# A change to a kernel

A Trainium2 kernel in Tile. Each change is traced through the code before it is run; then its result is given, and at the end why.

## The inputs

From the reference program:

~~~python
D_MODEL = 1024
BATCH = 1
SEQ = 256
DEPTH = 2
HEAD_DIM = 64
A_HEADS = 8
A_KV_HEADS = 2
B_GROUPS = ((128, 1), (512, 4), (2048, 16))
B_HEADS_PER_GROUP = 4
B_HEADS = len(B_GROUPS) * B_HEADS_PER_GROUP
GRID_W = 64
ROPE_THETA = 10000.0
Q_BLOCK = 128
N_EXPERTS = 16
N_GROUPS = 4
EXPERTS_PER_GROUP = N_EXPERTS // N_GROUPS
TOP_K = 2
D_EXPERT = 256
LN_EPS = 1e-5
RMS_EPS = 1e-6
DN_ALPHA = (2.0 * DEPTH) ** 0.25
DN_BETA = (8.0 * DEPTH) ** -0.25
A_Q = A_HEADS * HEAD_DIM
A_KV = A_KV_HEADS * HEAD_DIM
B_W = B_HEADS * HEAD_DIM
B_OUT = B_HEADS_PER_GROUP * HEAD_DIM
N_IN = A_Q + 2 * A_KV + 3 * B_W + 2 * D_MODEL
IN_SPLITS = (A_Q, A_Q + A_KV, A_Q + 2 * A_KV, A_Q + 2 * A_KV + B_W,
             A_Q + 2 * A_KV + 2 * B_W, A_Q + 2 * A_KV + 3 * B_W)
N_MEM = 256
N_BRANCH = 4
BRANCH_WIDTH = D_MODEL // N_BRANCH
IN_WIDTH = 9 * BRANCH_WIDTH
RET_HEADS = BRANCH_WIDTH // HEAD_DIM
RET_CHUNK = 128
POOL_WINDOWS = (2, 4, 8, 16)
POOL_GROUPS = len(POOL_WINDOWS)
def setup_inputs(seed=0):
    out = dict(first_inputs(seed))
    for name, value in second_inputs(seed + 1).items():
        if name != "x":
            out[name + "_2"] = value
    return out
def setup_inputs(seed=0):
    import zlib
    import numpy as np
    out = dict(_drawn_inputs(seed))
    spreads = {}
    factors = {'b_ada': 2.77,
     'q_norm_g': 8.0,
     'k_norm_g': 8.0,
     'norm_mem_g_2': 8.0,
     'ret_norm_g_2': 6.711,
     'pool_scale_2': 4.303,
     'na_q_norm_g_2': 8.0,
     'na_k_norm_g_2': 8.0,
     'na_rpb_2': 64.0,
     'mem_q_norm_g_2': 8.0,
     'mem_k_norm_g_2': 8.0,
     'norm_ffn_g_2': 2.978}
    for name, (base, spread) in spreads.items():
        noise = np.random.default_rng([zlib.crc32(name.encode()), seed]).standard_normal(out[name].shape)
        drawn = base * np.exp(spread * noise) if base else spread * noise
        out[name] = __import__('jax').numpy.asarray(drawn.astype(out[name].dtype))
    for name, factor in factors.items():
        out[name] = (out[name] * factor).astype(out[name].dtype)
    return out
~~~

## The kernel

This version passes the check below. Parts that the changes do not touch are left out, as marked.

~~~python
import math
from contextlib import ExitStack
import numpy as np
import concourse.bass as bass
import concourse.tile as tile
from concourse import mybir
F = mybir.dt.float32
R = mybir.dt.float32r
I32 = mybir.dt.int32
AF = mybir.ActivationFunctionType
OP = mybir.AluOpType
AX = mybir.AxisListType
DEPTH = 2
D = 1024
S = 256
NE = 16
FF = 2816
ALPHA = (2.0 * DEPTH) ** 0.25
LN_EPS = 1e-5
RMS_EPS = 1e-6
SLOPES = [2.0 ** (-8.0 * (h + 1) / 12) for h in range(12)]
NB8, NRAW, NHI, NLO, NT2 = 10, 4, 3, 3, 6
CV_C = 0
CV_BADA = 8
CV_MIX = CV_BADA + 96
CV_MEM = CV_MIX + 16
CV_FFN = CV_MEM + 16
CV_PSC = CV_FFN + 16
CV_RET = CV_PSC + 4
CV_NAQ = CV_RET + 4
CV_NAK = CV_NAQ + 2
CV_MQ = CV_NAK + 2
CV_MK = CV_MQ + 2
CV_N = CV_MK + 2
class Net:
    def __init__(self, tc, a, out, ctx, dbg=None):
        self.tc, self.nc, self.a, self.out = tc, tc.nc, a, out
        self.dbg_hook = dbg
        P = lambda name, bufs, **k: ctx.enter_context(tc.tile_pool(name=name, bufs=bufs, **k))
        self.const = P("const", 1)
        self.big = P("big", NB8)
        self.wr = P("wr", NRAW)
        self.wh = P("wh", NHI)
        self.wl = P("wl", NLO)
        self.sm = P("sm", 1)
        self.ps = P("ps", 1, space=bass.MemoryType.PSUM)
    def b8(self, shape, dt=F, name="b8"):
        return self.big.tile(shape, dt, name=name, tag="b8")
    def t2(self, shape, dt=F, name="t2"):
        return self.sm.tile(shape, dt, name=name, tag="t2", bufs=NT2)
    def small(self, shape, name, bufs=2, dt=F):
        return self.sm.tile(shape, dt, name=name, tag=name, bufs=bufs)
    def acc(self, name="acc"):
        return self.ps.tile([128, 512], F, name=name, tag="acc", bufs=4)
    def tp(self, name="tp"):
        return self.ps.tile([128, 512], F, name=name, tag="tp", bufs=2)
    def sb(self, name="sb"):
        return self.ps.tile([128, 512], F, name=name, tag="sb", bufs=2)
    def dbg(self, name, ap):
        if self.dbg_hook:
            self.dbg_hook(self, name, ap)
    def raw(self, pieces, shape):
        r = self.wr.tile(shape, F, name="wraw", tag="wraw")
        for sl, ap in pieces:
            self.nc.sync.dma_start(sl(r), ap)
        return r
    def split(self, pieces, shape):
        r = self.raw(pieces, shape)
        h = self.wh.tile(shape, R, name="whi", tag="whi")
        l = self.wl.tile(shape, R, name="wlo", tag="wlo")
        self.nc.scalar.copy(h, r)
        self.nc.vector.tensor_sub(l, r, h.bitcast(F))
        return h, l
    @staticmethod
    def rows(w, k0, nk, c0, nc_):
        ld = w.shape[1]
        return bass.AP(tensor=w.tensor, offset=w.offset + k0 * 128 * ld + c0,
                       ap=[[ld, 128], [128 * ld, nk], [1, nc_]])
    def wblk(self, w, k0, nk, c0, ncol):
        return self.split([(lambda t: t, self.rows(w, k0, nk, c0, ncol))], [128, nk, ncol])
    def mm3(self, ps, l, r, first, last):
        mm = self.nc.tensor.matmul
        mm(ps, l[0], r[0], start=first, stop=False)
        mm(ps, l[0], r[1], start=False, stop=False)
        mm(ps, l[1], r[0], start=False, stop=last)
    def rstd(self, var, n, eps, scale=1.0):
        nc = self.nc
        v = self.small([128, 16], "rs_v", 3)
        r = self.small([128, 16], "rs_r", 4)
        nc.vector.tensor_scalar(v[:, :n], var, scale, eps, op0=OP.mult, op1=OP.add)
        nc.gpsimd.tensor_tensor(r[:, :n], v[:, :n], self.mhalf[:, :n], op=OP.pow)
        return r[:, :n]
    def ln_stats(self, x):
        nc = self.nc
        st = self.small([128, 2, 6], "ln_st", 3)
        mv = self.small([128, 2], "ln_mv", 4)
        for k in range(2):
            nc.vector.bn_stats(st[:, k], x[:, k * 512:(k + 1) * 512])
        nc.vector.bn_aggr(mv, st)
        return mv[:, 0:1], self.rstd(mv[:, 1:2], 1, LN_EPS)
    def head_rstd(self, x, nh):
        nc = self.nc
        sq = self.t2([128, 512], name="sq")
        ss = self.small([128, 16], "ssq", 3)
        nc.scalar.activation(sq[:, :nh * 64], x, AF.Square)
        nc.vector.tensor_reduce(ss[:, :nh], sq[:, :nh * 64].rearrange("p (h d) -> p h d", d=64),
                                axis=AX.X, op=OP.add)
        return self.rstd(ss[:, :nh], nh, RMS_EPS, 1.0 / 64)
    def to_fm(self, z, scale=None, shift=None):
        nc = self.nc
        hi = self.b8([128, 8, 256], R, name="fm_hi")
        lo = self.b8([128, 8, 256], R, name="fm_lo")
        for b in range(4):
            p = self.tp()
            for i in range(2):
                for t in range(2):
                    f = 2 * b + i
                    nc.tensor.transpose(p[:, i * 256 + t * 128:i * 256 + (t + 1) * 128],
                                        z[:, t, f * 128:(f + 1) * 128], self.ident)
            fs = slice(2 * b, 2 * b + 2)
            if shift is None:
                for i in range(2):
                    f = 2 * b + i
                    nc.scalar.activation(hi[:, f], p[:, i * 256:(i + 1) * 256], AF.Copy,
                                         scale=scale[:, f:f + 1])
                for i in range(2):
                    f = 2 * b + i
                    nc.vector.scalar_tensor_tensor(lo[:, f], p[:, i * 256:(i + 1) * 256],
                                                   scale[:, f:f + 1], hi[:, f].bitcast(F),
                                                   op0=OP.mult, op1=OP.subtract)
            else:
                v = self.t2([128, 2, 256], name="fmv")
                for i in range(2):
                    f = 2 * b + i
                    nc.scalar.activation(v[:, i], p[:, i * 256:(i + 1) * 256], AF.Identity,
                                         scale=scale[:, f:f + 1], bias=shift[:, f:f + 1])
                nc.vector.tensor_copy(hi[:, fs], v)
                nc.vector.tensor_sub(lo[:, fs], v, hi[:, fs].bitcast(F))
        return hi, lo
    def proj_tm(self, x, w, c0, ncol, tok=2):
        nk = w.shape[0] // 128
        kb = 2048 // ncol
        banks = [self.acc() for _ in range(tok)]
        for k0 in range(0, nk, kb):
            n = min(kb, nk - k0)
            h, l = self.wblk(w, k0, n, c0, ncol)
            self._tm(banks, x, (h, l), k0, n, ncol, k0 == 0, k0 + n == nk)
        return banks
    def _tm(self, banks, x, hl, k0, n, ncol, first, last):
        for t, ps in enumerate(banks):
            ts = slice(t * 128, (t + 1) * 128)
            for k in range(n):
                f = k0 + k
                self.mm3(ps[:, :ncol], (x[0][:, f, ts], x[1][:, f, ts]), (hl[0][:, k], hl[1][:, k]),
                         first and k == 0, last and k == n - 1)
    def fm_bank(self, x, hl, col0, nk, nfeat=2, kf=0):
        ps = self.acc()
        for i in range(nfeat):
            cs = slice(col0 + i * 128, col0 + (i + 1) * 128)
            for k in range(nk):
                self.mm3(ps[:, i * 256:(i + 1) * 256], (hl[0][:, k, cs], hl[1][:, k, cs]),
                         (x[0][:, kf + k], x[1][:, kf + k]), k == 0, k == nk - 1)
        return ps
    def softmax2(self, s, n=2, w=256, inplace=False):
# ... lines 165 to 175 left out
        return p
    def split_to(self, hi, lo, ps, scale=None):
        nc = self.nc
        if scale is None:
            nc.scalar.copy(hi, ps)
            nc.vector.tensor_sub(lo, ps, hi.bitcast(F))
        else:
            nc.scalar.activation(hi, ps, AF.Copy, scale=scale)
            nc.vector.scalar_tensor_tensor(lo, ps, scale, hi.bitcast(F), op0=OP.mult, op1=OP.subtract)
    def setup(self):
        nc, a = self.nc, self.a
        C = lambda shape, name, dt=F: self.const.tile(shape, dt, name=name)
        self.cv = C([128, CV_N], "cv")
        self.ident = C([128, 128], "ident")
        self.x = self.b8([128, 2, D], name="x")
        nc.sync.dma_start(self.cv, a["cv"])
        nc.sync.dma_start(self.x, a["x"].rearrange("b (t p) d -> p (b t) d", p=128))
        nc.sync.dma_start(self.ident, a["k_ident"])
        self.iota = C([128, 128], "iota")
        self.tril = C([128, 128], "tril")
        self.gsel = C([128, 4, 4, 2], "gsel")
        nc.gpsimd.dma_start(self.iota, a["k_iota"])
        nc.gpsimd.dma_start(self.tril, a["k_tril"])
        nc.gpsimd.dma_start(self.gsel, a["k_gsel"])
        self.ones = C([128, 128], "ones")
        nc.vector.memset(self.ones, 1.0)
        self.mhalf = C([128, 16], "mhalf")
        nc.vector.memset(self.mhalf, -0.5)
        self.cond = C([128, 8], "cond")
        nc.scalar.activation(self.cond, self.cv[:, CV_C:CV_C + 8], AF.Silu)
        self.wrt = C([128, 8, NE], "wrt")
        nc.gpsimd.dma_start(self.wrt, self.rows(a["w_router"], 0, 8, 0, NE))
        self.rbias = C([128, NE], "rbias")
        nc.gpsimd.dma_start(self.rbias, bass.AP(tensor=a["router_bias"].tensor, offset=0,
                                                ap=[[0, 128], [1, NE]]))
    def ada_piece(self, l, pc):
        nc = self.nc
        w = self.a["w_ada"][l]
        acc = self.b8([128, 2048], name="ada_acc")
        for k in range(8):
            r = self.raw([(lambda t: t, bass.AP(tensor=w.tensor, offset=w.offset + k * 128 * 6 * D + pc * 2048,
                                                ap=[[6 * D, 128], [1, 2048]]))], [128, 2048])
            if k == 0:
                nc.vector.tensor_scalar_mul(acc, r, self.cond[:, 0:1])
            else:
                nc.vector.scalar_tensor_tensor(acc, r, self.cond[:, k:k + 1], acc, op0=OP.mult, op1=OP.add)
        return acc
    def ada_cols(self, l, acc, off, j, plus, name):
        nc = self.nc
        ps = self.tp()
        for f in range(8):
            nc.tensor.matmul(ps[:, f:f + 1], acc[:, off + f * 128:off + (f + 1) * 128],
                             self.ones[:, 0:1], start=True, stop=True)
        m = self.small([128, 8], name, 2)
        bc = CV_BADA + 48 * l + 8 * j
        nc.vector.scalar_tensor_tensor(m, ps[:, :8], float(plus), self.cv[:, bc:bc + 8],
                                       op0=OP.add, op1=OP.add)
        return m
    def ada_row(self, l, acc, off, j, scale):
        nc = self.nc
        row = self.small([128, D], "grow", 1)
        for h in range(2):
            bt = self.t2([1, 512], name="brow")
            c0 = l * 6 * D + j * D + h * 512
            nc.gpsimd.dma_start(bt, bass.AP(tensor=self.a["b_ada"].tensor, offset=c0, ap=[[512, 1], [1, 512]]))
            ps = self.tp()
            nc.tensor.matmul(ps, self.ones, acc[:, off + h * 512:off + (h + 1) * 512], start=True, stop=False)
            nc.tensor.matmul(ps, self.ones[0:1, :], bt, start=False, stop=True)
            nc.scalar.activation(row[:, h * 512:(h + 1) * 512], ps, AF.Copy, scale=float(scale))
        return row
    def bcast_row(self, dst, src, off, n):
        self.nc.gpsimd.dma_start(dst, bass.AP(tensor=src.tensor, offset=src.offset + off, ap=[[0, 128], [1, n]]))
# ... lines 248 to 261 left out
        sh2 = self.ada_cols(l, a1, 1024, 3, 0, "sh2")
        a2 = self.ada_piece(l, 2)
        sc2 = self.ada_cols(l, a2, 0, 4, 1, "sc2")
        banks = self.tm_out(self.mrg, a["w_out"][l], 8)
# ... lines 266 to 276 left out
        xb = self.b8([128, 2, D], name="xb")
        for t in range(2):
            nc.scalar.activation(xb[:, t], xm[:, t], AF.Copy, scale=float(ALPHA))
        g2 = self.ada_row(l, a2, 1024, 5, 1.0)
        banks = self.moe(l, z2, sc2, sh2, xb, g2)
# ... lines 282 to 288 left out
    def tm_out(self, x, w, nk, kb=2):
        banks = [[self.acc() for _ in range(2)] for _ in range(2)]
        for k0 in range(0, nk, kb):
# ... lines 292 to 300 left out
        return banks
    def residual(self, banks, x, g, alpha):
        nc = self.nc
        y = self.b8([128, 2, D], name="y")
# ... lines 305 to 315 left out
    def post_ln(self, y, lnr, xo):
        nc = self.nc
        for t in range(2):
            mu, rs = self.ln_stats(y[:, t])
            nc.vector.scalar_tensor_tensor(y[:, t], y[:, t], mu, lnr[:, 0], op0=OP.subtract, op1=OP.mult)
            nc.vector.scalar_tensor_tensor(xo[:, t], y[:, t], rs, lnr[:, 1], op0=OP.mult, op1=OP.add)
    def mixer(self, l, hT):
# ... lines 323 to 341 left out
        qaT = self.sm.tile([128, 4, 256], F, name="qaT", tag="s4a", bufs=1)
        kaT = self.sm.tile([128, 256], F, name="kaT", tag="kaT", bufs=1)
        qrs = []
        krs = []
        for t in range(2):
            nc.scalar.copy(va[:, t], kva[t][:, 128:256])
            for which, src, nh in ((0, qa[t][:, :512], 8), (1, kva[t][:, :128], 2)):
# ... lines 349 to 353 left out
                A = self.t2([128, nh, 64], name="ropeA")
                B = self.t2([128, nh, 32, 2], name="ropeB")
# ... lines 356 to 413 left out
        for dst, c0, sc in ((qdT, 768, 0.125), (kdT, 1536, 1.0)):
# ... lines 415 to 419 left out
        for c0, n in ((0, 512), (512, 256)):
# ... lines 421 to 425 left out
        ob = self.sm.tile([128, 2, 2, 256], R, name="ob", tag="s4b", bufs=1)
        for jp in range(2):
            o = None
            for js in range(2):
# ... lines 430 to 432 left out
                for t in range(2):
                    sb = self.sm.tile([128, 3, 256], F, name="sbias", tag="p3", bufs=2)
# ... lines 435 to 469 left out
        for b in range(2):
# ... lines 471 to 476 left out
            for i in range(2):
                ps = self.fm_bank((oa[:, 0], oa[:, 1]), hl, i * 256, 4)
                fs = slice(4 * b + 2 * i, 4 * b + 2 * i + 2)
                nc.vector.scalar_tensor_tensor(mr[:, fs], gt[0][:, fs], 1.0, ps.rearrange("p (f w) -> p f w", f=2),
                                               op0=OP.add, op1=OP.mult)
        mh = self.b8([128, 8, 256], R, name="mrg_hi")
        ml = self.b8([128, 8, 256], R, name="mrg_lo")
        hl = self.wblk(a["w_branch_b"][l], 0, 2, 0, 1024)
        for b in range(4):
            ps = self.fm_bank((ob[:, 0], ob[:, 1]), hl, b * 256, 2)
            fs = slice(2 * b, 2 * b + 2)
            m = self.t2([128, 2, 256], name="m2")
            nc.vector.scalar_tensor_tensor(m, gt[1][:, fs], 1.0, ps.rearrange("p (f w) -> p f w", f=2),
                                           op0=OP.add, op1=OP.mult)
            nc.vector.tensor_add(m, m, mr[:, fs])
            nc.scalar.copy(mh[:, fs], m)
            nc.vector.tensor_sub(ml[:, fs], m, mh[:, fs].bitcast(F))
        self.mrg = ((lambda f: mh[:, f]), (lambda f: ml[:, f]))
    def moe(self, l, z, sc2, sh2, xb, g2):
        nc, a, tc = self.nc, self.a, self.tc
        wr = self.small([128, 8, NE], "wr2", 1)
        for f in range(8):
            nc.gpsimd.tensor_scalar_mul(wr[:, f], self.wrt[:, f], sc2[:, f:f + 1])
        ps = self.tp()
        for f in range(8):
            nc.tensor.matmul(ps[:, :NE], sh2[:, f:f + 1].to_broadcast([128, 128]), self.wrt[:, f],
                             start=(f == 0), stop=(f == 7))
        br = self.small([128, NE], "br", 1)
        nc.vector.tensor_copy(br, ps[:, :NE])
        zT = self.b8([128, 8, 256], name="zT")
        for b in range(4):
            p = self.tp()
            for i in range(2):
                for t in range(2):
                    f = 2 * b + i
                    nc.tensor.transpose(p[:, i * 256 + t * 128:i * 256 + (t + 1) * 128],
                                        z[:, t, f * 128:(f + 1) * 128], self.ident)
            nc.scalar.copy(zT[:, 2 * b:2 * b + 2], p)
        lg = self.small([128, 2, NE], "lg", 1)
        ps = self.sb()
        for t in range(2):
            for f in range(8):
# ... lines 519 to 541 left out
        mem = self.small([128, 2, 4], "mem", 2)
        gm = self.small([128, 2], "gm2", 1)
        eq = self.small([128, 2, 4], "eq", 1)
        nc.vector.tensor_reduce(gm, gs, axis=AX.X, op=OP.max)
        nc.vector.tensor_tensor(eq, gs, gm[:, :, None].to_broadcast([128, 2, 4]), op=OP.is_equal)
        io4 = self.iota[:, 0:4]
        nc.vector.scalar_tensor_tensor(eq, eq, -8.0, io4[:, None, :].to_broadcast([128, 2, 4]),
                                       op0=OP.mult, op1=OP.add)
        nc.vector.tensor_reduce(gm, eq, axis=AX.X, op=OP.min)
        nc.vector.tensor_scalar_add(gm, gm, 8.0)
        nc.vector.tensor_tensor(mem, io4[:, None, :].to_broadcast([128, 2, 4]),
                                gm[:, :, None].to_broadcast([128, 2, 4]), op=OP.is_equal)
        gtt = self.small([128, 8, 4, 4], "gtt", 1)
        eqt = self.small([128, 8, 4, 4], "eqt", 1)
        so = sel[:, :, None, :].to_broadcast([128, 8, 4, 4])
        se = sel[:, :, :, None].to_broadcast([128, 8, 4, 4])
        nc.vector.tensor_tensor(gtt, so, se, op=OP.is_gt)
        nc.vector.tensor_tensor(eqt, so, se, op=OP.is_equal)
        nc.vector.tensor_mul(eqt, eqt, self.gsel[:, :, :, 0][:, None].to_broadcast([128, 8, 4, 4]))
        nc.vector.tensor_add(gtt, gtt, eqt)
        rk = self.small([128, 8, 4], "rk", 1)
        nc.vector.tensor_reduce(rk, gtt, axis=AX.X, op=OP.add)
        ch = self.small([128, 8, 4], "ch", 1)
        nc.vector.scalar_tensor_tensor(ch, rk, 1.5, mem.rearrange("p t g -> p (t g)")[:, :, None].to_broadcast([128, 8, 4]),
                                       op0=OP.is_lt, op1=OP.mult)
        nc.vector.tensor_mul(ch, ch, sg.rearrange("p t (g e) -> p (t g) e", e=4))
        cs = self.small([128, 2], "cs", 1)
        nc.vector.tensor_reduce(cs, ch.rearrange("p (t g) e -> p t (g e)", t=2), axis=AX.X, op=OP.add)
        rc = self.small([128, 2], "rc", 1)
        nc.vector.reciprocal(rc, cs)
        cw = self.small([128, 2, NE], "cw", 1)
        nc.vector.tensor_tensor(cw, ch.rearrange("p (t g) e -> p t (g e)", t=2),
                                rc[:, :, None].to_broadcast([128, 2, NE]), op=OP.mult)
        ps = self.sb()
        nc.tensor.matmul(ps[:, 0:4], self.tril, mem[:, 0], start=True, stop=True)
        nc.tensor.matmul(ps[:, 4:8], self.ones, mem[:, 0], start=True, stop=False)
        nc.tensor.matmul(ps[:, 4:8], self.tril, mem[:, 1], start=False, stop=True)
        nc.tensor.matmul(ps[:, 8:12], self.ones, mem[:, 0], start=True, stop=False)
        nc.tensor.matmul(ps[:, 8:12], self.ones, mem[:, 1], start=False, stop=True)
        pos = self.small([128, 2, 4], "pos", 2)
        nc.vector.scalar_tensor_tensor(pos, mem, -4096.0, ps[:, 0:8].rearrange("p (t g) -> p t g", t=2),
                                       op0=OP.mult, op1=OP.add)
        nc.vector.tensor_scalar_add(pos, pos, 4096.0)
        mx = self.small([128, 1], "mx", 1)
        nc.vector.tensor_reduce(mx, ps[:, 8:12], axis=AX.X, op=OP.max)
        ov = self.small([128, 1], "ov", 2, I32)
        nc.vector.tensor_scalar(ov, mx, 128.5, None, op0=OP.is_gt)
        zh = self.b8([128, 2, D], R, name="zh")
        zl = self.b8([128, 2, D], R, name="zl")
        for t in range(2):
            nc.scalar.copy(zh[:, t], z[:, t])
            nc.vector.tensor_sub(zl[:, t], z[:, t], zh[:, t].bitcast(F))
        banks = self.moe_pass(l, pos, zh, zl, sc2, sh2, cw)
        self.ov = ov
        return banks
    def expert(self, l, e, hx, cws, y, first, last):
        nc, a = self.nc, self.a
        wg, wu, wd = a["w_exp_gate"][l][e], a["w_exp_up"][l][e], a["w_exp_down"][l][e]
        ps = self.acc()
        for k0 in range(0, 8, 4):
            h, lo = self.split([((lambda t: t[:, :, 0:256]), self.rows(wg, k0, 4, 0, 256)),
                                ((lambda t: t[:, :, 256:512]), self.rows(wu, k0, 4, 0, 256))], [128, 4, 512])
            for k in range(4):
                f = k0 + k
                self.mm3(ps, (hx[0](f), hx[1](f)), (h[:, k], lo[:, k]), f == 0, f == 7)
        h, lo = self.wblk(wd, 0, 2, 0, 1024)
        si = self.t2([128, 256], name="si")
        nc.scalar.activation(si, ps[:, 0:256], AF.Silu)
        ac = self.t2([128, 256], name="ac")
        nc.vector.scalar_tensor_tensor(ac, si, cws, ps[:, 256:512], op0=OP.mult, op1=OP.mult)
        p = self.tp()
        for c in range(2):
            nc.tensor.transpose(p[:, c * 128:(c + 1) * 128], ac[:, c * 128:(c + 1) * 128], self.ident)
        at = self.small([128, 2, 2, 128], "at", 2, R)
        self.split_to(at[:, 0], at[:, 1], p[:, :256].rearrange("p (c s) -> p c s", c=2))
        for c in range(2):
            for hf in range(2):
                hs = slice(hf * 512, (hf + 1) * 512)
                self.mm3(y[hf], (at[:, 0, c], at[:, 1, c]), (h[:, c, hs], lo[:, c, hs]),
                         first and c == 0, last and c == 1)
    def moe_pass(self, l, pos, zh, zl, sc2, sh2, cw):
        nc = self.nc
        dd = self.b8([128, 2, 4, 128], R, name="dd")
        for g in range(4):
            for t in range(2):
                nc.vector.tensor_scalar(dd[:, t, g], self.iota, pos[:, t, g:g + 1], None, op0=OP.is_equal)
        hh = [self.b8([128, 4, 512], R, name="hgh") for _ in range(2)]
        hl = [self.b8([128, 4, 512], R, name="hgl") for _ in range(2)]
        for f in range(8):
            ps = self.acc()
            fs = slice(f * 128, (f + 1) * 128)
            n = 0
            for zz in (zh, zl):
                for t in range(2):
                    nc.tensor.matmul(ps, zz[:, t, fs], dd[:, t].rearrange("p g s -> p (g s)"),
                                     start=(n == 0), stop=(n == 3))
                    n += 1
            v = self.t2([128, 512], name="hv")
            nc.scalar.activation(v, ps, AF.Identity, scale=sc2[:, f:f + 1], bias=sh2[:, f:f + 1])
            nc.scalar.copy(hh[f // 4][:, f % 4], v)
            nc.vector.tensor_sub(hl[f // 4][:, f % 4], v, hh[f // 4][:, f % 4].bitcast(F))
        dT = self.b8([128, 4, 256], R, name="dT")
        for gg in range(2):
            p = self.tp()
            for i in range(2):
                for t in range(2):
                    nc.tensor.transpose(p[:, i * 256 + t * 128:i * 256 + (t + 1) * 128],
                                        dd[:, t, 2 * gg + i].bitcast(F), self.ident)
            nc.vector.tensor_copy(dT[:, 2 * gg:2 * gg + 2], p)
        ps = self.tp()
        for g in range(4):
            for t in range(2):
                nc.tensor.matmul(ps[:, g * 4:(g + 1) * 4], dd[:, t, g].bitcast(F), cw[:, t, g * 4:(g + 1) * 4],
                                 start=(t == 0), stop=(t == 1))
        cws = self.small([128, NE], "cws", 1)
        nc.vector.tensor_copy(cws, ps[:, :NE])
        ys = []
        for g in range(4):
            y = [self.sb(), self.sb()]
            gs = slice(g * 128, (g + 1) * 128)
            hx = ((lambda f: hh[f // 4][:, f % 4, gs]), (lambda f: hl[f // 4][:, f % 4, gs]))
            for i in range(4):
                e = 4 * g + i
                self.expert(l, e, hx, cws[:, e:e + 1], y, i == 0, i == 3)
            yy = self.b8([128, 2, 1024], R, name="yy")
            for hf in range(2):
                hs = slice(hf * 512, (hf + 1) * 512)
                self.split_to(yy[:, 0, hs], yy[:, 1, hs], y[hf])
            ys.append(yy)
        banks = [[self.acc() for _ in range(2)] for _ in range(2)]
        for t in range(2):
            for hf in range(2):
                n = 0
                for g in range(4):
                    for i in range(2):
                        nc.tensor.matmul(banks[t][hf], dT[:, g, t * 128:(t + 1) * 128],
                                         ys[g][:, i, hf * 512:(hf + 1) * 512], start=(n == 0), stop=(n == 7))
                        n += 1
        return banks
    def rms_z(self, x):
        nc = self.nc
        z = self.b8([128, 2, D], name="zr")
        for t in range(2):
            ss = self.small([128, 1], "rms_ss", 3)
            nc.scalar.activation(z[:, t], x[:, t], AF.Square, accum_out=ss)
            rs = self.rstd(ss, 1, RMS_EPS, 1.0 / D)
            nc.vector.tensor_scalar_mul(z[:, t], x[:, t], rs)
        return z
    def mem_kv(self, l):
        nc, a = self.nc, self.a
        m = self.b8([128, 2, D], name="mem")
        nc.gpsimd.dma_start(m, a["mem_2"].rearrange("b (t p) d -> p (b t) d", p=128))
        z = self.rms_z(m)
        mT = self.to_fm(z, self.cv[:, CV_MEM + 8 * l:CV_MEM + 8 * l + 8])
        bk = self.proj_tm(mT, a["w_mem_kv_2"][l], 0, 512)
        mkv = self.sm.tile([128, 2, 2, 256], F, name="mkv", tag="s4b", bufs=1)
        mkT, mv = mkv[:, 0], mkv[:, 1]
        p = self.tp()
        for t in range(2):
            nc.scalar.copy(mv[:, t], bk[t][:, 256:512])
            rs = self.head_rstd(bk[t][:, :256], 4)
            n = self.t2([128, 4, 64], name="mkn")
            nc.vector.tensor_mul(n, bk[t][:, :256].rearrange("p (h d) -> p h d", d=64),
                                 rs[:, :, None].to_broadcast([128, 4, 64]))
            nf = n.rearrange("p h d -> p (h d)")
            for c in range(2):
                nc.tensor.transpose(p[:, c * 256 + t * 128:c * 256 + (t + 1) * 128],
                                    nf[:, c * 128:(c + 1) * 128], self.ident)
        nc.scalar.activation(mkT, p.rearrange("p (c w) -> p c w", c=2), AF.Copy,
                             scale=self.cv[:, CV_MK + l:CV_MK + l + 1])
        return mkT, mv
    def decay(self, l):
        nc = self.nc
        x = self.small([128, 8], "dec_x", 1)
        for i, nm in enumerate(("ret_decay_fwd_2", "ret_decay_bwd_2")):
            self.bcast_row(x[:, 4 * i:4 * i + 4], self.a[nm][l], 0, 4)
        u = self.small([128, 8], "dec_u", 1)
        s = self.small([128, 8], "dec_s", 1)
        q = self.small([128, 8], "dec_q", 1)
        p = self.small([128, 8], "dec_p", 1)
        nc.vector.scalar_tensor_tensor(u, x, -1.0, x, op0=OP.mult, op1=OP.min)
        nc.scalar.activation(u, u, AF.Exp)
        nc.vector.tensor_scalar_add(s, u, 2.0)
# ... lines 725 to 737 left out
        for h in range(4):
            m = self.t2([128, 2, 256], name="dexp")
            nc.vector.tensor_scalar_mul(m, dt[:, 0], lg[:, h:h + 1])
            nc.vector.scalar_tensor_tensor(m, dt[:, 1], lg[:, 4 + h:5 + h], m, op0=OP.mult, op1=OP.add)
            nc.scalar.activation(dec[:, h], m, AF.Exp)
        return dec
    def heads_fm(self, srcs, nh, outs):
        nc = self.nc
        ns = []
        for t in range(2):
            rs = self.head_rstd(srcs[t], nh)
            n = self.t2([128, nh, 64], name="hn")
            nc.vector.tensor_mul(n, srcs[t].rearrange("p (h d) -> p h d", d=64),
                                 rs[:, :, None].to_broadcast([128, nh, 64]))
            ns.append(n.rearrange("p h d -> p (h d)"))
        for i, (dst, gain) in enumerate(outs):
            p = self.tp()
            for c in range(2):
                for t in range(2):
                    nc.tensor.transpose(p[:, c * 256 + t * 128:c * 256 + (t + 1) * 128],
                                        ns[t][:, (2 * i + c) * 128:(2 * i + c + 1) * 128], self.ident)
            nc.scalar.activation(dst, p.rearrange("p (c w) -> p c w", c=2), AF.Copy, scale=gain)
    def full_attn(self, qT, kT, v, voff, bias, oh, ol):
        nc = self.nc
        for hp in range(2):
            pr = []
            for i in range(2):
                s = self.sb()
                hs = slice(i * 64, (i + 1) * 64)
                for t in range(2):
                    nc.tensor.matmul(s[:, t * 256:(t + 1) * 256], qT[hs, hp, t * 128:(t + 1) * 128], kT[hs, hp],
                                     start=True, stop=True)
                sv = s.rearrange("p (n w) -> p n w", n=2)
                if bias is not None:
                    sx = self.t2([128, 2, 256], name="sx")
                    nc.vector.tensor_add(sx, sv, bias[:, :, 2 * hp + i])
                    sv = sx
                pr.append(self.softmax2(sv))
            o = self.acc("oat")
            for i in range(2):
                p = self.tp()
                for t in range(2):
                    for c in range(2):
                        nc.tensor.transpose(p[:, c * 256 + t * 128:c * 256 + (t + 1) * 128],
                                            pr[i][:, t, c * 128:(c + 1) * 128], self.ident)
                pt = self.t2([128, 2, 256], name="pt")
                nc.scalar.copy(pt, p.rearrange("p (c q) -> p c q", c=2))
                for c in range(2):
                    h = 2 * hp + i
                    nc.tensor.matmul(o[i * 64:(i + 1) * 64, :256], v[:, c, voff + h * 64:voff + (h + 1) * 64],
                                     pt[:, c], start=(c == 0), stop=(c == 1))
            self.split_to(oh[:, hp], ol[:, hp], o[:, :256])
    def block2(self, l):
        nc, a = self.nc, self.a
# ... lines 792 to 803 left out
        for t in range(2):
            v = bk[t].rearrange("p (h d) -> p h d", d=64)
            A = self.t2([128, 8, 64], name="rotA")
            B = self.t2([128, 8, 64], name="rotB")
# ... lines 808 to 828 left out
        banks = [self.acc() for _ in range(2)]
        for k0 in (0, 4):
# ... lines 831 to 842 left out
        for h in range(4):
# ... lines 844 to 851 left out
            for t in range(2):
                for m in range(2):
                    nc.tensor.matmul(ro[:, t * 256 + h * 64:t * 256 + (h + 1) * 64], wt[:, m, t * 128:(t + 1) * 128],
                                     rvp[:, m, h * 64:(h + 1) * 64], start=(m == 0), stop=(m == 1))
        p = self.tp()
        for t in range(2):
            src = ro[:, t * 256:(t + 1) * 256]
# ... lines 859 to 864 left out
            for c in range(2):
                nc.tensor.transpose(p[:, c * 256 + t * 128:c * 256 + (t + 1) * 128],
                                    uf[:, c * 128:(c + 1) * 128], self.ident)
        for c in range(2):
            self.split_to(bh[:, 0, c], bl[:, 0, c], p[:, c * 256:(c + 1) * 256],
                          self.rgain[:, 2 * l + c:2 * l + c + 1])
        band = self.b8([128, 2, 4, 256], name="band")
# ... lines 872 to 874 left out
        for g in range(4):
            hs = slice((g % 2) * 64, (g % 2 + 1) * 64)
            nc.gpsimd.dma_start(pw[hs, g // 2, hs], a["pool_w_2"][l][g])
        for c in range(2):
            po = self.sb()
            for i in range(2):
                g = 2 * c + i
# ... lines 882 to 884 left out
            pf = self.t2([128, 256], name="pf")
            nc.scalar.copy(pf, po[:, :256])
            pm = self.sb()
            nc.tensor.matmul(pm[:, :256], pw[:, c], pf, start=True, stop=True)
            self.split_to(bh[:, 1, c], bl[:, 1, c], pm[:, :256],
                          self.cv[:, CV_PSC + 2 * l + c:CV_PSC + 2 * l + c + 1])
        bias = self.b8([128, 2, 4, 256], name="nab")
        nc.gpsimd.dma_start(bias, a["rpb"][l])
        msk = self.t2([128, 2, 256], name="namask")
        nc.gpsimd.dma_start(msk, a["k_namask"])
        for h in range(4):
            nc.gpsimd.tensor_add(bias[:, :, h], bias[:, :, h], msk)
        bk = self.proj_tm(hT, w, 1280, 512)
        nqT = self.t2([128, 2, 256], name="nqT")
# ... lines 899 to 902 left out
        for t in range(2):
            nc.scalar.copy(nv[:, t], bk[t][:, :256])
        mqT = self.t2([128, 2, 256], name="mqT")
        self.heads_fm([bk[t][:, 256:512] for t in range(2)], 4, [(mqT, self.gq8[:, 2 + l:3 + l])])
        self.full_attn(nqT, nkT, nv, 0, bias, bh[:, 2], bl[:, 2])
        self.full_attn(mqT, mkT, mv, 0, None, bh[:, 3], bl[:, 3])
        mh = self.b8([128, 8, 256], R, name="mrg_hi")
# ... lines 910 to 912 left out
        for n in range(4):
            gt = self.b8([128, 8, 256], name="gate")
            gts.append(gt)
            for b in range(4):
                hl = self.wblk(a["w_gate_2"][l], 0, 8, n * D + b * 256, 256)
                ps = self.fm_bank(hT, hl, 0, 8)
                nc.scalar.activation(gt[:, 2 * b:2 * b + 2], ps, AF.Tanh, scale=0.5)
        for n in range(4):
            hl = self.wblk(a["w_branch_2"][l][n], 0, 2, 0, 1024)
            for b in range(4):
                ps = self.fm_bank((bh[:, n], bl[:, n]), hl, b * 256, 2)
                fs = slice(2 * b, 2 * b + 2)
                m = self.t2([128, 2, 256], name="m2")
                dst = mr[:, fs] if n == 0 else m
                nc.vector.scalar_tensor_tensor(dst, gts[n][:, fs], 1.0, ps.rearrange("p (f w) -> p f w", f=2),
                                               op0=OP.add, op1=OP.mult)
                if n:
                    nc.vector.tensor_add(mr[:, fs], mr[:, fs], m)
                if n == 3:
                    nc.scalar.copy(mh[:, fs], mr[:, fs])
                    nc.vector.tensor_sub(ml[:, fs], mr[:, fs], mh[:, fs].bitcast(F))
        banks = self.tm_out(((lambda f: mh[:, f]), (lambda f: ml[:, f])), a["w_out_2"][l], 8)
        xm = self.b8([128, 2, D], name="xm2")
        for t in range(2):
            for h in range(2):
                hs = slice(h * 512, (h + 1) * 512)
                nc.vector.scalar_tensor_tensor(xm[:, t, hs], banks[t][h], 0.5, x[:, t, hs], op0=OP.mult, op1=OP.add)
        self.dbg(f"x2m{l}", xm)
        z = self.rms_z(xm)
        hT = self.to_fm(z, self.cv[:, CV_FFN + 8 * l:CV_FFN + 8 * l + 8])
        ah = [self.b8([128, 8, 256], R, name="act_hi") for _ in range(3)]
        al = [self.b8([128, 8, 256], R, name="act_lo") for _ in range(3)]
        w = a["w_ffn_in_2"][l]
        for b in range(11):
            ha = self.wblk(w, 0, 8, b * 256, 256)
            pa = self.fm_bank(hT, ha, 0, 8)
            hg = self.wblk(w, 0, 8, FF + b * 256, 256)
            pg = self.fm_bank(hT, hg, 0, 8)
            sa = self.t2([128, 512], name="sa")
            nc.scalar.activation(sa, pa, AF.Silu)
            nc.vector.tensor_mul(sa, sa, pg)
            f0 = 2 * b
            o = slice(f0 % 8, f0 % 8 + 2)
            sv = sa.rearrange("p (f w) -> p f w", f=2)
            nc.scalar.copy(ah[f0 // 8][:, o], sv)
            nc.vector.tensor_sub(al[f0 // 8][:, o], sv, ah[f0 // 8][:, o].bitcast(F))
        banks = self.tm_out(((lambda f: ah[f // 8][:, f % 8]), (lambda f: al[f // 8][:, f % 8])),
                            a["w_ffn_out_2"][l], 22)
        xo = self.b8([128, 2, D], name="x")
        for t in range(2):
            for h in range(2):
                hs = slice(h * 512, (h + 1) * 512)
                nc.vector.tensor_add(xo[:, t, hs], banks[t][h], xm[:, t, hs])
                if l == DEPTH - 1:
                    nc.sync.dma_start(self.out.rearrange("b (t p) d -> p (b t) d", p=128)[:, t, hs], xo[:, t, hs])
        self.x = xo
        self.dbg(f"x2f{l}", xo)
    def run(self, stop=99):
        nc = self.nc
        self.setup()
        self.gq8 = self.const.tile([128, 4], F, name="gq8")
        nc.vector.tensor_scalar_mul(self.gq8[:, 0:2], self.cv[:, CV_NAQ:CV_NAQ + 2], 0.125)
        nc.vector.tensor_scalar_mul(self.gq8[:, 2:4], self.cv[:, CV_MQ:CV_MQ + 2], 0.125)
        self.rgain = self.const.tile([128, 4], F, name="rgain")
        nc.vector.tensor_scalar_mul(self.rgain, self.cv[:, CV_RET:CV_RET + 4], 0.5)
        n = 0
        for blk in (self.block1, self.block2):
            for l in range(DEPTH):
                if n < stop:
                    blk(l)
                n += 1
def _constants():
    f = np.float32
    p = np.arange(S)
    row, col = (p // 64).astype(f), (p % 64).astype(f)
    inv = (np.float32(10000.0) ** (-np.arange(0, 32, 2, dtype=f) / np.float32(32))).astype(f)
    ang = np.concatenate([row[:, None] * inv, col[:, None] * inv], -1).astype(f)
    co, si = np.cos(ang).astype(f), np.sin(ang).astype(f)
    cc = np.repeat(co, 2, -1)
    ss = np.stack([-si, si], -1).reshape(S, 64)
    tok = lambda t: np.ascontiguousarray(t.reshape(2, 128, *t.shape[1:]).swapaxes(0, 1), dtype=f)
    rope = tok(np.stack([cc, ss], 1))
    inv = (np.float32(10000.0) ** (-np.arange(32, dtype=f) / np.float32(32))).astype(f)
    ang = (p.astype(f)[:, None] * inv[None, :]).astype(f)
    co, si = np.cos(ang).astype(f), np.sin(ang).astype(f)
    rot = tok(np.stack([np.concatenate([co, co], -1), np.concatenate([-si, si], -1)], 1))
    d = np.abs(p[:, None] - p[None, :])
    ds = []
    for win, dil in ((128, 1), (512, 4), (2048, 16)):
        ok = (d % dil == 0) & (d <= dil * (win // (2 * dil)))
        ds.append(np.where(ok, d, 1e30).astype(f))
    dist = tok(np.stack(ds, 1))
    up = (p[None, :] - p[:, None]).astype(f)
    steps = np.ascontiguousarray(tok(np.stack([np.maximum(up, 0), np.maximum(-up, 0)], 1)).swapaxes(1, 2))
    bands = []
    for win in (2, 4, 8, 16):
        h = win // 2
        lo, hi = np.clip(p - h, 0, S), np.clip(p + h, 0, S)
        m = ((p[:, None] >= lo[None]) & (p[:, None] < hi[None])).astype(f) / (hi - lo)[None].astype(f)
        bands.append(m - np.eye(S, dtype=f))
    band = tok(np.stack(bands, 1))
    c = p % 64
# ... lines 1015 to 1020 left out
    return {
        "k_ident": np.eye(128, dtype=f), "k_iota": np.tile(k.astype(f), (128, 1)),
# ... lines 1023 to 1025 left out
def _lay_out(inp):
    c = lambda v: np.ascontiguousarray(v).reshape(-1, 128).T
    two = lambda v: np.concatenate([v, v]).reshape(-1, 128).T
    cols = [c(inp["c"]), c(inp["b_ada"])]
    cols += [c(inp[k]) for k in ("norm_mix_g_2", "norm_mem_g_2", "norm_ffn_g_2", "pool_scale_2", "ret_norm_g_2")]
# ... lines 1031 to 1038 left out
    for k in ("x", "w_ada", "b_ada", "w_in", "q_norm_g", "k_norm_g", "w_branch_a", "w_branch_b", "w_out",
              "ln1_g", "ln1_b", "w_router", "router_bias", "w_exp_gate", "w_exp_up", "w_exp_down", "ln2_g", "ln2_b",
              "mem_2", "w_in_2", "w_gate_2", "ret_decay_fwd_2", "ret_decay_bwd_2", "pool_w_2", "w_mem_kv_2",
              "w_branch_2", "w_out_2", "w_ffn_in_2", "w_ffn_out_2"):
        arr[k] = np.ascontiguousarray(inp[k])
    arr.update(_constants())
    return arr
def kernel(**inputs):
    import concourse.bacc as bacc
    from concourse.bass_utils import run_bass_kernel_spmd
    arrays = _lay_out({k: np.asarray(v) for k, v in inputs.items()})
    nc = bacc.Bacc("TRN2", target_bir_lowering=False, num_devices=1)
    aps = {k: nc.dram_tensor("in_" + k, v.shape, mybir.dt.from_np(v.dtype), kind="ExternalInput").ap()
           for k, v in arrays.items()}
    out = nc.dram_tensor("out", (1, S, D), F, kind="ExternalOutput").ap()
    with tile.TileContext(nc) as tc, ExitStack() as ctx:
        Net(tc, aps, out, ctx).run()
    r = run_bass_kernel_spmd(nc, [{"in_" + k: v for k, v in arrays.items()}], core_ids=[0])
    return r.results[0]["out"]
~~~

## The check

Each version is built for the chip and then run in the instruction-level simulator with its race detector on. The run must end, and the outputs must be finite and agree with the reference within bounds. A version can fail by a data race, a semaphore race, a deadlock, NaN or inf, wrong values, a read of memory that it has not written, or a refusal by the build. The simulator fills memory that was never written with NaN and refuses most reads of bytes that still belong to an earlier tile. Tile gives a tile its slot at its first write; tiles of one tag take their slots in the order in which the code first writes them, while other ready work may be reordered; a deadlock over slots is found when the kernel is built. The race detector takes semaphore waits and drains, with what follows from them, as order. Queue order serves between TensorE's matmuls and transposes, except in the row-tile case below; on another engine it does not order a compute instruction's write after an earlier compute instruction's read, whatever the distance. It also counts as data races, when nothing orders them, two engines on one PSUM bank and 32-partition quadrant, reads included; two matmuls from different row tiles of one tiling mode into one bank and quadrant; and two Pool instructions in which different Q7 cores both read or both write the same 16 partitions, the cores being counted from each operand's start partition. A wait on an engine's compute instruction covers its earlier compute instructions. Most reads of SBUF or PSUM bytes last written under another tensor's name are refused, padding included.

## Change 1, to the kernel above

~~~diff
--- before.py
+++ after.py
@@ -36,6 +36,7 @@
     def __init__(self, tc, a, out, ctx, dbg=None):
         self.tc, self.nc, self.a, self.out = tc, tc.nc, a, out
         self.dbg_hook = dbg
+        self.ctx = ctx
         P = lambda name, bufs, **k: ctx.enter_context(tc.tile_pool(name=name, bufs=bufs, **k))
         self.const = P("const", 1)
         self.big = P("big", NB8)
@@ -591,9 +592,7 @@
         for t in range(2):
             nc.scalar.copy(zh[:, t], z[:, t])
             nc.vector.tensor_sub(zl[:, t], z[:, t], zh[:, t].bitcast(F))
-        banks = self.moe_pass(l, pos, zh, zl, sc2, sh2, cw)
-        self.ov = ov
-        return banks
+        return self.moe_pass(l, pos, z, zh, zl, sc2, sh2, cw, ov, xb, g2)
     def expert(self, l, e, hx, cws, y, first, last):
         nc, a = self.nc, self.a
         wg, wu, wd = a["w_exp_gate"][l][e], a["w_exp_up"][l][e], a["w_exp_down"][l][e]
@@ -619,7 +618,7 @@
                 hs = slice(hf * 512, (hf + 1) * 512)
                 self.mm3(y[hf], (at[:, 0, c], at[:, 1, c]), (h[:, c, hs], lo[:, c, hs]),
                          first and c == 0, last and c == 1)
-    def moe_pass(self, l, pos, zh, zl, sc2, sh2, cw):
+    def moe_pass(self, l, pos, z, zh, zl, sc2, sh2, cw, ov, xb, g2):
         nc = self.nc
         dd = self.b8([128, 2, 4, 128], R, name="dd")
         for g in range(4):
@@ -640,14 +639,15 @@
             nc.scalar.activation(v, ps, AF.Identity, scale=sc2[:, f:f + 1], bias=sh2[:, f:f + 1])
             nc.scalar.copy(hh[f // 4][:, f % 4], v)
             nc.vector.tensor_sub(hl[f // 4][:, f % 4], v, hh[f // 4][:, f % 4].bitcast(F))
-        dT = self.b8([128, 4, 256], R, name="dT")
+        dT = []
         for gg in range(2):
             p = self.tp()
             for i in range(2):
                 for t in range(2):
                     nc.tensor.transpose(p[:, i * 256 + t * 128:i * 256 + (t + 1) * 128],
                                         dd[:, t, 2 * gg + i].bitcast(F), self.ident)
-            nc.vector.tensor_copy(dT[:, 2 * gg:2 * gg + 2], p)
+            dT.append(self.t2([128, 2, 256], R, name="dT"))
+            nc.vector.tensor_copy(dT[gg], p.rearrange("p (g w) -> p g w", g=2))
         ps = self.tp()
         for g in range(4):
             for t in range(2):
@@ -668,16 +668,76 @@
                 hs = slice(hf * 512, (hf + 1) * 512)
                 self.split_to(yy[:, 0, hs], yy[:, 1, hs], y[hf])
             ys.append(yy)
+        flag = nc.values_load(ov[0:1, 0:1], min_val=0, max_val=1)
+        with self.tc.If(flag > 0):
+            self.moe_rest(l, pos, z, sc2, sh2, cw, xb, g2)
         banks = [[self.acc() for _ in range(2)] for _ in range(2)]
         for t in range(2):
             for hf in range(2):
                 n = 0
                 for g in range(4):
                     for i in range(2):
-                        nc.tensor.matmul(banks[t][hf], dT[:, g, t * 128:(t + 1) * 128],
+                        nc.tensor.matmul(banks[t][hf], dT[g // 2][:, g % 2, t * 128:(t + 1) * 128],
                                          ys[g][:, i, hf * 512:(hf + 1) * 512], start=(n == 0), stop=(n == 7))
                         n += 1
         return banks
+    def moe_rest(self, l, pos, z, sc2, sh2, cw, xb, g2):
+        nc, a = self.nc, self.a
+        mm = nc.tensor.matmul
+        p2 = self.small([128, 2, 4], "pos2", 1)
+        nc.vector.tensor_scalar_add(p2, pos, -128.0)
+        wt = self.b8([128, 2048], name="rest_w")
+        hy = self.b8([128, 2, 1024], name="rest_hy")
+        hx = hy[:, 0].rearrange("p (f s) -> p f s", f=8)
+        y2 = hy[:, 1]
+        dd = self.t2([128, 2, 128], name="rest_d")
+        dT = self.t2([128, 256], name="rest_dT")
+        v = self.t2([128, 512], name="rest_v")
+        ac = self.t2([128, 2, 256], name="rest_a")
+        cws = self.small([128, 4], "cws2", 1)
+        pa, pt, y = self.acc(), self.tp(), [self.sb(), self.sb()]
+        wv = wt.rearrange("p (k c) -> p k c", k=4)
+        for g in range(4):
+            for t in range(2):
+                nc.vector.tensor_scalar(dd[:, t], self.iota, p2[:, t, g:g + 1], None, op0=OP.is_equal)
+            for f in range(8):
+                for t in range(2):
+                    mm(pa[:, :128], z[:, t, f * 128:(f + 1) * 128], dd[:, t], start=(t == 0), stop=(t == 1))
+                nc.scalar.activation(hx[:, f], pa[:, :128], AF.Identity, scale=sc2[:, f:f + 1], bias=sh2[:, f:f + 1])
+            for t in range(2):
+                nc.tensor.transpose(pt[:, t * 128:(t + 1) * 128], dd[:, t], self.ident)
+            nc.vector.tensor_copy(dT, pt[:, :256])
+            for t in range(2):
+                mm(pt[:, :4], dd[:, t], cw[:, t, g * 4:(g + 1) * 4], start=(t == 0), stop=(t == 1))
+            nc.vector.tensor_copy(cws, pt[:, :4])
+            for i in range(4):
+                e = 4 * g + i
+                for k0 in range(0, 8, 4):
+                    for c0, w in ((0, a["w_exp_gate"]), (256, a["w_exp_up"])):
+                        nc.sync.dma_start(wv[:, :, c0:c0 + 256], self.rows(w[l][e], k0, 4, 0, 256))
+                    for k in range(4):
+                        f = k0 + k
+                        mm(pa, hx[:, f], wv[:, k], start=(f == 0), stop=(f == 7))
+                nc.scalar.activation(ac[:, 0], pa[:, 0:256], AF.Silu)
+                nc.vector.scalar_tensor_tensor(ac[:, 0], ac[:, 0], cws[:, i:i + 1], pa[:, 256:512],
+                                               op0=OP.mult, op1=OP.mult)
+                for c in range(2):
+                    nc.tensor.transpose(pt[:, c * 128:(c + 1) * 128], ac[:, 0, c * 128:(c + 1) * 128], self.ident)
+                nc.vector.tensor_copy(ac[:, 1], pt[:, :256])
+                nc.sync.dma_start(wt.rearrange("p (k c) -> p k c", k=2), self.rows(a["w_exp_down"][l][e], 0, 2, 0, 1024))
+                for c in range(2):
+                    for hf in range(2):
+                        mm(y[hf], ac[:, 1, c * 128:(c + 1) * 128],
+                           wt[:, c * 1024 + hf * 512:c * 1024 + (hf + 1) * 512],
+                           start=(i == 0 and c == 0), stop=(i == 3 and c == 1))
+            for hf in range(2):
+                nc.scalar.copy(y2[:, hf * 512:(hf + 1) * 512], y[hf])
+            for t in range(2):
+                for hf in range(2):
+                    hs = slice(hf * 512, (hf + 1) * 512)
+                    mm(pa, dT[:, t * 128:(t + 1) * 128], y2[:, hs], start=True, stop=True)
+                    nc.vector.tensor_mul(v, pa, g2[:, hs])
+                    nc.vector.tensor_add(xb[:, t, hs], xb[:, t, hs], v)
     def rms_z(self, x):
         nc = self.nc
         z = self.b8([128, 2, D], name="zr")
@@ -969,6 +1029,7 @@
         self.dbg(f"x2f{l}", xo)
     def run(self, stop=99):
         nc = self.nc
+        self.ctx.enter_context(self.tc.manual_schedule(engines={mybir.EngineType.Pool, mybir.EngineType.SP}))
         self.setup()
         self.gq8 = self.const.tile([128, 4], F, name="gq8")
         nc.vector.tensor_scalar_mul(self.gq8[:, 0:2], self.cv[:, CV_NAQ:CV_NAQ + 2], 0.125)
~~~

### Trace

1. Hunks in order.
 - `__init__` stores `self.ctx`.
 - `moe` returns `moe_pass(l, pos, z, zh, zl, sc2, sh2, cw, ov, xb, g2)` and no longer sets `self.ov`.
 - `moe_pass` gets the longer signature. `dT` turns from one `b8` tile into two `t2` tiles `[128, 2, 256]` R.
 - After the experts come `values_load(ov[0:1, 0:1])`, `tc.If(flag > 0)` and `moe_rest`. The final matmuls index `dT[g // 2][:, g % 2, ...]`.
 - `moe_rest` is new: smalls `pos2` and `cws2`, two `b8`, four `t2`, one `acc`, one `tp`, two `sb`. It adds to `xb`.
 - `run` enters `manual_schedule` for Pool and SP.

2. Names. `self.ctx` is set in `__init__` before `run` uses it. Does anything still read `self.ov`? No printed line does; lines 282 to 288 of block1 are left out, so this stays open. The call passes eleven arguments and the definition takes the same eleven in the same order. `self.tc` exists.

3. `b8` slots, 10 of 8 KiB. In the old code the count with `hh` and `hl` live reached `xb`, two `hh`, two `hl`, `dT` and three `yy`: 1+4+1+3 = 9. So at most one other tile in `b8` can have been live there. In the new code `z` stays live until `moe_rest`, while `dT` has left the tag. At the gather: `xb`, `z`, `zh`, `zl`, `dd`, two `hh`, two `hl` = 9. The first `yy` makes 7: `xb`, `z`, two `hh`, two `hl` and itself. Before it, `zh` and `zl` are past their last gather matmul, and `dd` is past the `cws` matmul, leaving four slots for the four `yy`. The third `yy` makes `xb`, `z`, 4, 3 = 9, and the fourth comes only after `hh` and `hl` are done. Does this need strict rotation of slots? No: `xb` already outlived more than ten later tiles in the passing code, so a free slot is taken wherever it is. Inside the If, `hh` and `hl` are done, so `xb`, `z`, four `yy`, `wt` and `hy` make 8. It fits.

4. `t2` slots, 6 of 2 KiB. `dT[0]` and `dT[1]` take 2·256·4 = 2048 bytes each and are held through 16 experts. Each expert uses `si` and `ac`, leaving four slots for them. Could `moe_rest` starve? It writes `rest_d` (1 KiB), `rest_dT` (1 KiB), `rest_a` (2 KiB) and `rest_v` (2 KiB): 4 + 2 = 6 exactly. The last expert's `si` and `ac` end before `y` is complete, with no reader that depends on the If. Later `t2` tiles are first written after these four in code order, so none takes a slot ahead of them. The count closes at 6 of 6.

5. PSUM. `moe_rest` takes `pa` (acc, 1 of 4), `pt` (tp, 1 of 2) and both `sb`. Group 3's `y` is read out by `split_to(..., y[hf])`, which precedes the If and does not need it. After the If, `banks` take all four `acc`; `pa` is first written earlier in code order and its last read is `tensor_mul(v, pa, ...)` in the block. Could `banks` be started before the block and hold all four? The tag's first-write order puts `pa` first, so no cycle arises.

6. The `dT` index. Transposes for `gg`, `i`, `t` land at column i·256 + t·128. The copy sees `p` as `[128, 2, 256]`. For g = 0: `dT[0][:, 0]`; g = 1: `dT[0][:, 1]`; g = 3: `dT[1][:, 1]`, which holds group 2·1+1 = 3. Right. Both operands of the last matmul are R, as before. `t2(shape, dt, name)` takes R as its second argument.

7. The flag. `ov` is I32 from `is_gt` on `mx`, and `mx` comes from `self.ones` matmuls, so partition 0 carries the totals' maximum. It is written before the load, and its tag has two slots for two layers. The value is 0 or 1, inside the given bounds. Tile supplies the waits.

8. `moe_rest`, first trip g = 0. `p2 = pos - 128`: members ranked 128 and up become 0 to 127; nonmembers carry +4096 and never match `iota`. `mm(pa[:, :128], z[...], dd[:, t])` gives [feature, slot] for f, start at t = 0 and stop at t = 1; `activation` puts it in `hx[:, f]`, where `hy[:, 0]` has 1024 = 8·128 elements. The f = 1 matmul overwrites the bank after that read, a dependency Tile tracks. Are f = 0 and f = 7 both written before the experts read `hx`? The loop covers all eight. `pt` gets two transposes, is copied to `dT`, then `pt[:, :4]` takes `cws`, copied out before expert transposes reuse the bank.

9. Expert i = 0. `wv` is `[128, 4, 512]` over 2048 words. Two DMAs fill columns 0:256 and 256:512 for k0 = 0, then again for k0 = 4 after the matmuls have read. The Trainium skill's DMA page says queue order does not order dependent DMAs; Tile's semaphores do, since both accesses carry the name `wt`. `pa` accumulates f = 0 to 7, start at 0, stop at 7. `ac[:, 0]` takes Silu, then a product with one PSUM tensor input only, which the skill's PSUM page permits. The transposes give [hidden, slot] in `ac[:, 1]`. The down weight fills all 2048 words; column c·1024 + hf·512 reaches 1536 + 512 = 2048 at the last trip. `y[hf]` starts at i = 0, c = 0 and stops at i = 3, c = 1, and no other group opens in those two `sb` banks.

10. The end of a group. `y2` is written for both halves before `mm(pa, dT[...], y2[:, hs])`. That yields [token, 512], times `g2[:, hs]`, added to `xb`. Tokens outside the overflow get zero. The main pass matches ranks below 128 only, so nothing is counted twice. `residual` is partly left out; `g2` scaling beside an `xb` already scaled by ALPHA fits its call. For g = 3 the same tiles are rewritten, each WAR pair tracked. If the branch is not taken, `xb` is already complete and no later line reads the block's tiles.

11. Operand legality. All new matmuls are fp32 on both sides over 128 partitions, at most 512 columns, one bank. No new Pool instruction touches PSUM or adds overlapping core traffic. The DMAs end in SBUF.

12. `manual_schedule`. Pool and SP keep code order. Does code order close a cycle with slots? Every tag's first writes are in code order as well, and steps 3 to 5 show a free slot at each point in code order, so a code-order queue never waits for something behind it. The If needs nothing behind it. The added `pos2` and `cws2` are 32 and 16 bytes before padding; the space total cannot be formed from what is printed, and the growth is small.

13. Weighing. No fault follows from the printed lines. The riskiest access is the extended life of `z` with four `yy`, closed by `dT.append(self.t2(...))`, which frees the tenth `b8` slot. Next is the exact 6 of 6 in `t2`. What stays open is an unseen reader of `self.ov` and the builder's handling of the If under a manual order. The forecast is a pass.

Verdict before the run: it passes the check (chance of passing: 77 in 100).

### Result

The version passed the check.

## Why change 1 passed

A near version deadlocked:

~~~text
DeadlockException: Deadlock detected!
Tile dec_l_14360 (needed by I-14361, InstTensorScalarPtr from kernel.py::781) is waiting for a slot of tag 'dec_l' (without tag= or offset=, a tile's tag is its name) of pool 'sm' (bufs=1); all of that tag's slots are held by dec_l_10420.
Tile dd2_3622 (needed by I-3619, BassTileConditionalBlock from kernel.py::671) is waiting for a slot of tag 't2' of pool 'sm' (bufs=6); only 2 of that tag's slots are held (by dT_2485, dT_2492), but this control-flow block can't start until as many are free as its body uses.
If the tiles on a line above must be live at the same time, raise bufs= for their tag or give some of them another tag.
[cut]
~~~

From that version to this one (the hunks that bear on the fault; one other is left out):

~~~diff
--- before.py
+++ after.py
@@ -682,48 +683,60 @@
         return banks
     def moe_rest(self, l, pos, z, sc2, sh2, cw, xb, g2):
-        nc = self.nc
+        nc, a = self.nc, self.a
+        mm = nc.tensor.matmul
         p2 = self.small([128, 2, 4], "pos2", 1)
         nc.vector.tensor_scalar_add(p2, pos, -128.0)
+        wt = self.b8([128, 2048], name="rest_w")
+        hy = self.b8([128, 2, 1024], name="rest_hy")
+        hx = hy[:, 0].rearrange("p (f s) -> p f s", f=8)
+        y2 = hy[:, 1]
+        dd = self.t2([128, 2, 128], name="rest_d")
+        dT = self.t2([128, 256], name="rest_dT")
+        v = self.t2([128, 512], name="rest_v")
+        ac = self.t2([128, 2, 256], name="rest_a")
+        cws = self.small([128, 4], "cws2", 1)
+        pa, pt, y = self.acc(), self.tp(), [self.sb(), self.sb()]
+        wv = wt.rearrange("p (k c) -> p k c", k=4)
         for g in range(4):
-            dd = self.t2([128, 2, 128], name="dd2")
             for t in range(2):
                 nc.vector.tensor_scalar(dd[:, t], self.iota, p2[:, t, g:g + 1], None, op0=OP.is_equal)
-            hx = self.b8([128, 2, 8, 128], R, name="hx2")
             for f in range(8):
-                ps = self.acc()
-                fs = slice(f * 128, (f + 1) * 128)
-                for t in range(2):
-                    nc.tensor.matmul(ps[:, :128], z[:, t, fs], dd[:, t], start=(t == 0), stop=(t == 1))
-                v = self.t2([128, 128], name="hv2")
-                nc.scalar.activation(v, ps[:, :128], AF.Identity, scale=sc2[:, f:f + 1], bias=sh2[:, f:f + 1])
-                nc.scalar.copy(hx[:, 0, f], v)
-                nc.vector.tensor_sub(hx[:, 1, f], v, hx[:, 0, f].bitcast(F))
-            p = self.tp()
+                for t in range(2):
+                    mm(pa[:, :128], z[:, t, f * 128:(f + 1) * 128], dd[:, t], start=(t == 0), stop=(t == 1))
+                nc.scalar.activation(hx[:, f], pa[:, :128], AF.Identity, scale=sc2[:, f:f + 1], bias=sh2[:, f:f + 1])
             for t in range(2):
-                nc.tensor.transpose(p[:, t * 128:(t + 1) * 128], dd[:, t], self.ident)
-            dT = self.t2([128, 256], R, name="dT2")
-            nc.vector.tensor_copy(dT, p[:, :256])
-            p = self.tp()
+                nc.tensor.transpose(pt[:, t * 128:(t + 1) * 128], dd[:, t], self.ident)
+            nc.vector.tensor_copy(dT, pt[:, :256])
             for t in range(2):
-                nc.tensor.matmul(p[:, :4], dd[:, t], cw[:, t, g * 4:(g + 1) * 4], start=(t == 0), stop=(t == 1))
-            cws = self.small([128, 4], "cws2", 1)
-            nc.vector.tensor_copy(cws, p[:, :4])
-            y = [self.sb(), self.sb()]
+                mm(pt[:, :4], dd[:, t], cw[:, t, g * 4:(g + 1) * 4], start=(t == 0), stop=(t == 1))
+            nc.vector.tensor_copy(cws, pt[:, :4])
             for i in range(4):
-                self.expert(l, 4 * g + i, ((lambda f: hx[:, 0, f]), (lambda f: hx[:, 1, f])), cws[:, i:i + 1], y,
-                            i == 0, i == 3)
-            yy = self.b8([128, 2, 1024], R, name="yy2")
+                e = 4 * g + i
+                for k0 in range(0, 8, 4):
+                    for c0, w in ((0, a["w_exp_gate"]), (256, a["w_exp_up"])):
+                        nc.sync.dma_start(wv[:, :, c0:c0 + 256], self.rows(w[l][e], k0, 4, 0, 256))
+                    for k in range(4):
+                        f = k0 + k
+                        mm(pa, hx[:, f], wv[:, k], start=(f == 0), stop=(f == 7))
+                nc.scalar.activation(ac[:, 0], pa[:, 0:256], AF.Silu)
+                nc.vector.scalar_tensor_tensor(ac[:, 0], ac[:, 0], cws[:, i:i + 1], pa[:, 256:512],
+                                               op0=OP.mult, op1=OP.mult)
+                for c in range(2):
+                    nc.tensor.transpose(pt[:, c * 128:(c + 1) * 128], ac[:, 0, c * 128:(c + 1) * 128], self.ident)
+                nc.vector.tensor_copy(ac[:, 1], pt[:, :256])
+                nc.sync.dma_start(wt.rearrange("p (k c) -> p k c", k=2), self.rows(a["w_exp_down"][l][e], 0, 2, 0, 1024))
+                for c in range(2):
+                    for hf in range(2):
+                        mm(y[hf], ac[:, 1, c * 128:(c + 1) * 128],
+                           wt[:, c * 1024 + hf * 512:c * 1024 + (hf + 1) * 512],
+                           start=(i == 0 and c == 0), stop=(i == 3 and c == 1))
             for hf in range(2):
-                hs = slice(hf * 512, (hf + 1) * 512)
-                self.split_to(yy[:, 0, hs], yy[:, 1, hs], y[hf])
+                nc.scalar.copy(y2[:, hf * 512:(hf + 1) * 512], y[hf])
             for t in range(2):
                 for hf in range(2):
                     hs = slice(hf * 512, (hf + 1) * 512)
-                    ps = self.acc()
-                    for i in range(2):
-                        nc.tensor.matmul(ps, dT[:, t * 128:(t + 1) * 128], yy[:, i, hs], start=(i == 0), stop=(i == 1))
-                    m = self.t2([128, 512], name="gm")
-                    nc.vector.tensor_mul(m, ps, g2[:, hs])
-                    nc.vector.tensor_add(xb[:, t, hs], xb[:, t, hs], m)
+                    mm(pa, dT[:, t * 128:(t + 1) * 128], y2[:, hs], start=True, stop=True)
+                    nc.vector.tensor_mul(v, pa, g2[:, hs])
+                    nc.vector.tensor_add(xb[:, t, hs], xb[:, t, hs], v)
     def rms_z(self, x):
         nc = self.nc
@@ -1017,4 +1030,5 @@
     def run(self, stop=99):
         nc = self.nc
+        self.ctx.enter_context(self.tc.manual_schedule(engines={mybir.EngineType.Pool, mybir.EngineType.SP}))
         self.setup()
         self.gq8 = self.const.tile([128, 4], F, name="gq8")
~~~

The place most easily broken is tag `t2` (`NT2` = 6) at `with self.tc.If(flag > 0)`. `dT[0]` and `dT[1]` are read after the block, so they hold two slots across it and leave four.

The deciding rule comes from the message: a control-flow block "can't start until as many are free as its body uses", and "only 2 of that tag's slots are held (by dT_2485, dT_2492)". The near body therefore demanded more than four. It wrote `dd2`, `hv2`, `dT2` and `gm` inside its loops, and `self.expert` added `si` and `ac`: six kinds of `t2` tile. The builder's exact count is not printed.

This version creates `rest_d`, `rest_dT`, `rest_v` and `rest_a` once, before the loop, and does not call `expert`. Four plus two makes six. The other tags fit too: `b8` needs `xb`, `z`, four `yy`, `wt` and `hy`, 8 of 10; PSUM needs one `acc`, one `tp` and two `sb`.

The `dec_l` line is likely a consequence: `dec_l_14360` asked for its slot early, while `dec_l_10420` was still held for work behind the stuck block. The added `manual_schedule` for Pool and SP may restrain such early work, but neither edit was tried alone (not run).

On a chip. No chip run of this version is shown, and a pass in the simulator leaves that open.

The trace in hindsight. Step 4 decided it: two held `dT` tiles plus four body tiles, "6 of 6". It did not state that the block needs its slots free together, though its count meets that rule.

Step 12 overreaches with "steps 3 to 5 show a free slot at each point": those steps count only `b8`, `t2` and the PSUM tags around the MoE, not `dec_l` or the rest of the kernel.

Step 13 ranks the `b8` life of `z` above `t2`, while the near run failed on `t2`.

Step 8's ranks rest on `k_tril`, whose contents are left out. Step 2's doubt about `self.ov` and step 13's about the If under manual order are settled by the pass.

To carry over. When a conditional block is added in Tile, count per tag the tiles its body uses, called helpers included, and where other tiles of that tag are held across it for later readers, add those; the sum must then fit `bufs`.
